# A change to a kernel

A Trainium2 kernel in raw Bass. Each change is traced through the code before it is run; then its result is given, and at the end why.

## The inputs

From the reference program:

~~~python
D_MODEL = 1024
BATCH = 1
SEQ = 256
DEPTH = 1
N_MEM = 256
D_MIX = D_MODEL
HEAD_DIM = 64
NSA_HEADS = 8
NSA_KV_HEADS = 2
NSA_WIDTH = NSA_HEADS * HEAD_DIM
NSA_KV_WIDTH = NSA_KV_HEADS * HEAD_DIM
CONV_WIDTH = D_MIX - NSA_WIDTH
CONV_K = 3
CMP_LEN = 32
CMP_STRIDE = 16
CMP_HIDDEN = 256
SEL_LEN = 64
N_SEL = 16
WINDOW = 512
Q_BLK = 128
ROPE_THETA = 10000.0
XATTN_HEADS = 4
XATTN_HEAD_DIM = D_MODEL // XATTN_HEADS
N_EXPERTS = 32
TOP_K = 4
D_FF = D_MODEL
SWIGLU_LIMIT = 7.0
SWIGLU_ALPHA = 1.702
MOE_BLK = 128
RMS_EPS = 1e-5
NEG_INF = -1e30
FORCED = 1e30
IN_SIZES = (NSA_WIDTH, NSA_KV_WIDTH, NSA_KV_WIDTH, NSA_KV_WIDTH, NSA_KV_WIDTH, NSA_KV_WIDTH, NSA_KV_WIDTH, 3 * NSA_HEADS, CONV_WIDTH, CONV_WIDTH, CONV_WIDTH)
IN_COLS = NSA_WIDTH + 6 * NSA_KV_WIDTH + 3 * NSA_HEADS + 3 * CONV_WIDTH
kernel_name = 'hymba_nsa_shortconv_moe_block'
~~~

The reference program's inputs, by name, type and shape:

~~~text
x: float32 [1, 256, 1024]
mem: float32 [1, 256, 1024]
positions: int32 [1, 256]
g_mix_norm: float32 [1, 1024]
w_mix_in: float32 [1, 1024, 2840]
cmp_pos_k: float32 [1, 32, 64]
cmp_pos_v: float32 [1, 32, 64]
cmp_w1_k: float32 [1, 2048, 256]
cmp_b1_k: float32 [1, 256]
cmp_w2_k: float32 [1, 256, 64]
cmp_w1_v: float32 [1, 2048, 256]
cmp_b1_v: float32 [1, 256]
cmp_w2_v: float32 [1, 256, 64]
conv_w: float32 [1, 3, 512]
g_nsa_out: float32 [1, 512]
g_conv_out: float32 [1, 512]
w_mix_out: float32 [1, 1024, 1024]
g_xattn_norm: float32 [1, 1024]
g_mem_norm: float32 [1, 1024]
w_xq: float32 [1, 1024, 1024]
w_xkv: float32 [1, 1024, 2048]
w_xo: float32 [1, 1024, 1024]
g_moe_norm: float32 [1, 1024]
w_router: float32 [1, 1024, 32]
b_router: float32 [1, 32]
w_gate_up: float32 [1, 32, 1024, 2048]
b_gate_up: float32 [1, 32, 2048]
w_down: float32 [1, 32, 1024, 1024]
b_down: float32 [1, 32, 1024]
g_final: float32 [1024]
~~~

## The kernel

This version passes the check below. Parts that the changes do not touch are left out, as marked.

~~~python
import math
import numpy as np
import concourse.bass as bass
from concourse import mybir
from contextlib import ExitStack
F32 = mybir.dt.float32
F32R = mybir.dt.float32r
BF16 = mybir.dt.bfloat16
I32 = mybir.dt.int32
ALU = mybir.AluOpType
ACT = mybir.ActivationFunctionType
AX = mybir.AxisListType.X
P = 128
BANK = 512
D = 1024
S = 256
T = S // P
KC = D // P
HD = 64
# ... lines 20 to 26 left out
XH, XD = 4, 256
E = 32
FF = 1024
LIM, ALPHA = 7.0, 1.702
SLOTS = 64
ROUNDS = S // SLOTS
RING = 11
FILLS = 6
GU_FILLS = 4
# ... lines 36 to 45 left out
    def link(ins, sem=None):
        sem = default if sem is None else sem
        key = id(sem)
        count[key] = count.get(key, 0) + 1
        ins.then_inc(sem, 1)
        eng.wait_ge(sem, count[key])
    return link
def trunk(nc, x, mem, positions, g_mix_norm, w_mix_in, cmp_pos_k, cmp_pos_v, cmp_w1_k, cmp_b1_k,
# ... lines 54 to 57 left out
    with ctx:
# ... lines 59 to 75 left out
        H = sb("H", [P, T, D])
# ... lines 77 to 81 left out
        XS = XM[:, 0:2048].rearrange("p (t n) -> p t n", t=T)
# ... lines 83 to 85 left out
        MV = mem_raw
        xtf, mtf = XMT[:, 0:2048], XMT[:, 2048:4096]
        XT = xtf.rearrange("p (k n) -> p k n", k=KC)
        ROW_AT = [(R, R_p, kc * ROWC) for kc in range(6)] + [(R, R_p, 22528), (A, A_p, ROWB * ROWC)]
# ... lines 90 to 115 left out
        eps = sb("eps", [P, 1])
        ss = sb("ss", [P, 4])
        rst = sb("rst", [P, 4])
# ... lines 119 to 122 left out
        turn = early_sb([P, T, 32])
# ... lines 124 to 162 left out
        def raw(u):
            base, at = unit_raw(u)
            return base[:, at:at + BANK]
        def low(u):
            base, at = unit_raw(u)
            return (R_p if base is R else A_p)[:, at:at + BANK]
        def high(u):
            if u >= UNITS_O:
                return QK_p[:, u % KC * BANK:(u % KC + 1) * BANK]
            if u >= UNITS:
                at = (12288, 4096)[u // KC - 7] + u % KC * BANK
# ... lines 174 to 212 left out
        U_FIRST = 2
# ... lines 214 to 223 left out
        sq_junk = [QK[:, 2048 + t * D:2048 + (t + 1) * D] for t in range(T)]
        P2T = xtf.rearrange("p (t h m n) -> p t h m n", t=T, h=XH, m=2)
        R_slot = [R[:, f * 4096:(f + 1) * 4096] for f in range(6)]
        ring = [R_slot[0], R_slot[2], R_slot[1], R_slot[3], A[:, 0:4096], XM[:, :], R_slot[4], QK[:, :], R_slot[5], XMT[:, :],
                MK[:, MOE_KEEP:MOE_KEEP + 4096]]
        BW = 2 * FF + D
        BD = BW // 4
        b_raw = convT[:].rearrange("p c n -> p (c n)")[:, 0:BD]
        b_dense = XMT[:, 2048:2048 + 3 * BD // 2].bitcast(BF16).rearrange("p (k n) -> p k n", k=3)
# ... lines 233 to 239 stand in the diff
        early_junk = convT[:].rearrange("p c n -> p (c n)")
        cvf = convT[:].rearrange("p c n -> p (c n)")
        xgT = cvf[:, 0:512].rearrange("p (m n) -> p m n", m=KC)
        selT = cvf[:, 512:768]
        selx = cvf[:, 768:896].rearrange("p (t n) -> p t n", t=T)
        ROW = ROUNDS * E
        keys = mkf[:, 0:T * ROW].rearrange("p (t c) -> p t c", t=T)
# ... lines 247 to 252 stand in the diff
        rtf = A[:, 7680:8192]
        rank = rtf[:, 0:SLOTS]
        lg = rtf[:, 64:128].rearrange("p (t e) -> p t e", t=T)
        gt = rtf[:, 128:192].rearrange("p (t e) -> p t e", t=T)
        eq = rtf[:, 192:256].rearrange("p (t e) -> p t e", t=T)
        cum = rtf[:, 256:320].rearrange("p (t e) -> p t e", t=T)
        gex = rtf[:, 320:384].rearrange("p (t e) -> p t e", t=T)
# ... lines 260 to 271 left out
        gfin = late[:, 0:D]
# ... lines 273 to 276 left out
        ps = ctx.enter_context(nc.psum_tensor("ps", [P, 8 * BANK], F32))
        def bank(i, n=1):
            return ps[:, i * BANK:(i + n) * BANK]
        G_BANK, U_BANK, O_BANK, X_BANK, Y_BANK = 0, 1, 2, 3, 4
# ... lines 281 to 297 left out
        dve_seq, act_seq = sem("dve_seq"), sem("act_seq")
# ... lines 299 to 327 left out
        freed = sem("freed")
        m_selx, m_selg, m_bsel, m_gath, m_xg = sem("m_selx"), sem("m_selg"), sem("m_bsel"), sem("m_gath"), sem("m_xg")
        m_gcl, m_swi, m_sg, m_h = sem("m_gcl"), sem("m_swi"), sem("m_sg"), sem("m_h")
        m_tr, m_hT, m_sgT, m_sTc, m_bias, m_o = (sem("m_tr"), sem("m_hT"), sem("m_sgT"), sem("m_sTc"), sem("m_bias"),
                                                 sem("m_o"))
        m_y, m_xr, m_xT = sem("m_y"), sem("m_xr"), sem("m_xT")
# ... lines 334 to 337 left out
        f_go = sem("f_go")
        f_root = sem("f_root")
        f_out = sem("f_out")
# ... lines 341 to 353 left out
        A_EXP, B_EXP = E - 2, E - 1
# ... lines 355 to 371 left out
        GU_A, GU_B, DN_A = FILLS * A_EXP + GU_FILLS, FILLS * A_EXP + 2 * GU_FILLS, FILLS * A_EXP + 2 * GU_FILLS + FILLS - GU_FILLS
        def spare_slot(j):
            return 6 + j % SPARE
        with nc.Block() as block:
            @block.sync
            def _(sp):
                for t in range(T):
                    sp.dma_start(H[:, t, :], x_v[:, t, :]).then_inc(ld_x[t], 16)
                for kc in range(KC):
                    base, _, at = ROW_AT[kc]
                    sp.dma_start(base[:, at:at + ROWC], w_mix_in[0, kc * P:(kc + 1) * P, 0:ROWC]).then_inc(ld_row[ROW_GROUP[kc][0]], 16)
# ... lines 383 to 405 left out
                sp.dma_start(w_xv, chunked(w_xkv[0, :, D:2 * D])).then_inc(ld_xv, 16)
# ... lines 407 to 409 left out
                sp.dma_start(w_a, chunked(w_xkv[0, :, 0:D])).then_inc(ld_xk, 16)
# ... lines 411 to 415 left out
                sp.dma_start(w_out[:, J:J + CC, :], chunked(w_mix_out[0, NSA:D, :])).then_inc(ld_out, 16)
# ... lines 417 to 420 left out
                for n in range(2):
                    sp.dma_start(w_o2[:, n], chunked(w_xo[0, :, n * BANK:(n + 1) * BANK])).then_inc(ld_o2, 16)
# ... lines 423 to 429 left out
                def fill_half(n, h):
# ... lines 431 to 438 left out
                    dst = ring[slot][:, 2048 * h:2048 * (h + 1)].rearrange("p (c n) -> p c n", c=c.stop - c.start)
                    sp.dma_start(dst, src[:, c, :]).then_inc(arrived[slot], 16)
                for n, (k, j) in enumerate(STREAM):
                    if n == FILLS * G_EXP + 2:
                        sp.wait_ge(dve_flg, 1)
                        more = sp.value_load(flg[0:1, 1:2], min_val=0, max_val=1)
                        with sp.If(more > 0):
                            with sp.Fori(0, ROUNDS - 1) as r:
                                on = sp.value_load(flg[0:1, bass.ds(r + 1, 1)], min_val=0, max_val=1)
                                with sp.If(on > 0):
                                    with sp.Fori(0, E) as e:
                                        for i in range(FILLS):
                                            sp.wait_ge(g_freed, r * (E * FILLS) + e * FILLS + i + 1)
                                            fill(bass.ds(e, 1), i, spare_slot(i)).then_inc(g_arr[i % SPARE], 16)
                            sp.wait_ge(g_done, 1)
                    if n == 2:
                        sp.wait_ge(pe_two, TWO["q", 1])
                        sp.dma_start(b_raw[:, 0:BANK], b_gate_up[0].rearrange("e (q n) -> (e q) n", q=4)).then_inc(ld_bias, 16)
                        sp.dma_start(b_raw[:, BANK:BD], b_down[0].rearrange("e (q n) -> (e q) n", q=4)).then_inc(ld_bias, 16)
                    if n == 5:
# ... lines 459 to 461 left out
                        for part in range(3):
                            rows = b_prt[part * E:(part + 1) * E, :]
                            sp.dma_start(rows[:, 0:2 * FF].rearrange("e (q n) -> e q n", q=4), b_dense[:, part, 0:BANK]).then_inc(ld_bias, 16)
                            sp.dma_start(rows[:, 2 * FF:BW].rearrange("e (q n) -> e q n", q=4), b_dense[:, part, BANK:BD]).then_inc(ld_bias, 16)
# ... lines 466 to 470 left out
                        fill(slice(1, 2), 4, ring_slot(1, 4)).then_inc(arrived[ring_slot(1, 4)], 16)
# ... lines 472 to 479 left out
                    if n in (RING, RING + GU_FILLS):
                        sp.wait_ge(pe_xo, 5 if n == RING else 6)
                        fill_half(n, 0)
                        sp.wait_ge(freed, n - RING + 1)
# ... lines 484 to 486 left out
                    if n >= RING:
                        sp.wait_ge(freed, n - RING + 1)
                    if n == FILLS * E - 1:
                        f = (j - GU_FILLS) * 4 * P
                        halves = w_down[0, k:k + 1, f:f + 4 * P, :].rearrange("o (p h c) n -> p h (o c n)", h=2, c=2)
                        sp.dma_start(ring[ring_slot(k, j)][:, 0:2 * D], halves[:, 0]).then_inc(arrived[ring_slot(k, j)], 16)
                        sp.dma_start(ring[ring_slot(k, j)][:, 2 * D:4 * D], halves[:, 1]).then_inc(ld_last, 16)
                    else:
# ... lines 495 to 503 stand in the diff
            def _(pool):
                link = links(pool, pool_seq)
                link(nc.gpsimd.memset(ident[:], 0.0))
                nc.gpsimd.affine_select(out=ident[:], in_=ident[:], compare_op=ALU.not_equal, fill=1.0, base=0,
                                        pattern=[[-1, P]], channel_multiplier=1).then_inc(pool_cst, 1)
                nc.gpsimd.memset(ones[:], 1.0).then_inc(pool_cst, 1)
                link(nc.gpsimd.memset(mask[:], 0.0))
                nc.gpsimd.affine_select(out=mask[:], in_=mask[:], compare_op=ALU.is_ge, fill=NEG, base=P,
                                        pattern=[[-1, S]], channel_multiplier=1).then_inc(pool_cst, 1)
# ... lines 513 to 526 left out
                def fold_squares(x):
                    link(nc.gpsimd.tensor_tensor(x[:, :, 0:2, :], x[:, :, 0:2, :], x[:, :, 2:4, :], ALU.add))
                    nc.gpsimd.tensor_tensor(x[:, :, 0, :], x[:, :, 0, :], x[:, :, 1, :], ALU.add).then_inc(pool_mix, 1)
# ... lines 530 to 544 left out
                link(nc.gpsimd.iota(iot.rearrange("p (s n) -> p s n", s=2), pattern=[[0, 2], [1, SLOTS]], base=0,
                                    channel_multiplier=0, allow_small_or_imprecise_dtypes=True), pool_moe)
                for part in range(3):
                    link(nc.gpsimd.iota(bdiff[part * E:(part + 1) * E], pattern=[[0, SLOTS]], base=0, channel_multiplier=1,
# ... lines 549 to 560 left out
            def _(act):
# ... lines 562 to 568 left out
                def x_high(b):
# ... lines 570 to 572 left out
                    for a in range(2):
                        c = 2 * b + a
                        nc.scalar.activation(x_hi[:, c, :], bank(3 + 4 * (b % 2))[:, a * S:(a + 1) * S], ACT.Copy,
                                             scale=gmx[:, c:c + 1]).then_inc(act_xhi, 1)
                def row_high(kc):
# ... lines 578 to 580 left out
                    base, _, at = ROW_AT[kc]
# ... lines 582 to 584 left out
                def unit_high(u):
# ... lines 586 to 602 left out
                    if UNITS <= u < UNITS_O:
                        nc.scalar.activation(high(u), raw(u), ACT.Copy, scale=prm[:, R_XA + kc:R_XA + kc + 1]).then_inc(act_uhi, 1)
                    else:
                        nc.scalar.copy(high(u), raw(u)).then_inc(act_uhi, 1)
# ... lines 607 to 614 left out
                for t in range(T):
                    act.wait_ge(ld_x[t], 16)
                    root(t, H[:, t, :], early_junk).then_inc(act_sqrt, 1)
# ... lines 618 to 631 left out
                def rows_out(t):
                    pr = bank(4 * t, 3)
                    nc.scalar.copy(kraw[:, t], pr[:, NSA:NSA + 768].rearrange("p (k n) -> p k n", k=3)[:, :, 0:P]).then_inc(act_rows, 1)
                    nc.scalar.activation(vrow[:, t, :, :], pr[:, 640:1408].rearrange("p (k n) -> p k n", k=3)[:, :, 0:P],
                                         ACT.Copy, scale=rst[:, t:t + 1]).then_inc(act_rows, 1)
# ... lines 637 to 650 left out
                for t in range(T):
                    nc.scalar.activation(u_sb[:, t, :], bank(UNIT_BANKS[1][t]), ACT.Copy, scale=rst[:, t:t + 1]).then_inc(act_cb, 1)
                    unit_high(19 + t)
                def mem_high(b):
                    act.wait_ge(pe_xmT, 4 + b + 1)
                    for a in range(2):
                        c = 2 * b + a
                        nc.scalar.activation(m_hi[:, c, :], bank((0, 4, 2, 6)[b])[:, a * S:(a + 1) * S], ACT.Copy,
                                             scale=prm[:, R_MEM + c:R_MEM + c + 1]).then_inc(act_xhi, 1)
                def taps_first(i):
# ... lines 661 to 664 left out
                    nc.scalar.activation(conv_y[:, i, :], uT, ACT.Copy, scale=prm[:, R_CW + 8 + i:R_CW + 8 + i + 1]).then_inc(act_cy, 1)
# ... lines 666 to 679 left out
                for t in range(T):
                    nc.scalar.activation(b_sb[:, t, :], bank(UNIT_BANKS[2][t]), ACT.Copy, scale=rst[:, t:t + 1]).then_inc(act_cb, 1)
                act.wait_ge(pe_cT, 1)
                nc.scalar.copy(qT[:, 0:2, :].rearrange("p a n -> p (a n)"), bank(0)).then_inc(act_qkT, 1)
                nc.scalar.copy(qT[:, 2:4, :].rearrange("p a n -> p (a n)"), bank(4)).then_inc(act_qkT, 1)
                nc.scalar.copy(kT.rearrange("p a n -> p (a n)"), bank(2)).then_inc(act_qkT, 1)
# ... lines 686 to 690 left out
                for c in range(CC):
                    nc.scalar.activation(mix_hi[1][:, c, :], conv_y[:, c, :], ACT.Copy,
                                         scale=prm[:, R_CNV + c:R_CNV + c + 1]).then_inc(act_thi, 1)
                def kv_out(i):
                    q, t = i // T, i % T
                    act.wait_ge(pe_unit, (q + 4) * KC)
                    dst = MV if q < 2 else k_rows
                    nc.scalar.activation(dst[:, t, (q % 2) * BANK:(q % 2 + 1) * BANK], bank(UNIT_BANKS[3 + q][t]), ACT.Copy,
                                         scale=rst[:, 2 + t:3 + t]).then_inc(act_kv, 1)
                def exps(n):
# ... lines 701 to 703 left out
                    for g in range(G):
                        for k in range(2):
                            nc.scalar.activation(Pb[:, n % 2, g, k, 0:nk], Pb[:, n % 2, g, k, 0:nk], ACT.Exp,
                                                 bias=nmx[:, n % 2, 2 * g + k:2 * g + k + 1],
                                                 accum_out=smx[:, n % 2, 2 * g + k:2 * g + k + 1]).then_inc(act_e, 1)
# ... lines 709 to 717 left out
                def hidden_out():
                    act.wait_ge(pe_hid, 1)
                    nc.scalar.copy(hid, bank(3)[:, 0:CHID]).then_inc(act_hid, 1)
                def hidden_exp():
                    act.wait_ge(dve_hx, 1)
                    nc.scalar.activation(hy, hy, ACT.Exp, scale=-2.0 * 0.7978845608028654).then_inc(act_hs, 1)
# ... lines 724 to 726 left out
                def cmp_out():
                    act.wait_ge(pe_hid, 5)
                    nc.scalar.copy(PTc, bank(3)).then_inc(act_ce, 1)
                def weight_high(i):
# ... lines 731 to 736 left out
                    nc.scalar.copy(wo_hi[:, c, :], w_out[:, c, :]).then_inc(act_whi, 1)
                def o_high(t):
                    act.wait_ge(pe_pv, t + 1)
                    o = bank(7 if t == 0 else 3).rearrange("p (j n) -> p j n", j=J)
                    for j in range(J):
                        nc.scalar.activation(mix_hi[0][:, j, t * P:(t + 1) * P], o[:, j, :], ACT.Copy,
                                             scale=prm[:, R_NSA + j:R_NSA + j + 1]).then_inc(act_thi, 1)
# ... lines 744 to 776 left out
                nc.scalar.activation(gsr[:, 0:2], bank(3)[:, 0:2], ACT.Sqrt, bias=eps[:], scale=1.0 / CONVW).then_inc(act_sst, 1)
# ... lines 778 to 785 left out
                nc.scalar.activation(gsr[:, 2:4], bank(2)[:, 0:2], ACT.Sqrt, bias=eps[:], scale=1.0 / NSA).then_inc(act_sst, 1)
                def second(what, t, b, dst, scale=None):
                    act.wait_ge(pe_two, TWO[what, t])
                    nc.scalar.activation(dst, bank(b), ACT.Copy, scale=1.0 if scale is None else scale).then_inc(act_two, 1)
                def split_high(what, t, dst):
                    act.wait_ge(pe_two, TWO[what, t])
                    for h in range(2):
                        nc.scalar.copy(dst[:, 4 * h:4 * h + 4, :], bank(4 * t + h).rearrange("p (c n) -> p c n", c=4)).then_inc(act_sp, 1)
                def second_gain(what, t, row):
                    act.wait_ge(pe_two, TWO[what, t])
                    for c in range(4, KC):
                        ins = nc.scalar.activation(h2T[:, c, t * P:(t + 1) * P], bank(4 * t + 1)[:, (c - 4) * P:(c - 3) * P],
                                                   ACT.Copy, scale=prm[:, row + c:row + c + 1])
                    ins.then_inc(act_two, 1)
# ... lines 800 to 803 left out
                for t in range(T):
                    act.wait_ge(dve_h1, T + t + 1)
                    root(t, H[:, t, :], sq_junk[t]).then_inc(act_rt, 1)
# ... lines 807 to 815 left out
                def exps2(t):
                    act.wait_ge(dve_m2, t + 1)
                    act.wait_ge(pe_two, TWO["qT", t])
                    for h in range(XH):
                        nc.scalar.activation(P2[:, t, h, :], bank(4 * t + 2, 2)[:, h * S:(h + 1) * S], ACT.Exp,
                                             bias=cnm[:, XH * t + h:XH * t + h + 1], scale=XD ** -0.5,
                                             accum_out=csm[:, XH * t + h:XH * t + h + 1]).then_inc(act_e2, 1)
                second("qT", 1, 5, last_half(qT2, 1))
                def pv_second(t):
                    act.wait_ge(pe_two, TWO["pv", t])
                    act.wait_ge(dve_sum2, t + 1)
                    for h in (2, 3):
                        ins = nc.scalar.activation(XS[:, t, h * XD:(h + 1) * XD], bank(4 * t + 3)[:, (h - 2) * XD:(h - 1) * XD],
                                                   ACT.Copy, scale=csm[:, XH * t + h:XH * t + h + 1])
                    ins.then_inc(act_two, 1)
                act.wait_ge(ld_bias, 16 * 2)
                nc.scalar.copy(b_dense[:, 0, :], b_raw).then_inc(act_part, 1)
# ... lines 833 to 845 left out
                nc.scalar.copy(b_dense[:, 2, :], b_raw).then_inc(act_part, 1)
# ... lines 847 to 852 left out
                for t in range(T):
                    act.wait_ge(dve_h2, 3 + t)
                    root(t, H[:, t, :], h2_junk).then_inc(act_rt, 1)
                    if t == 0:
                        second_gain("h2T", t, R_MOE)
                for t in range(T):
                    act.wait_ge(dve_ng, t + 1)
                    nc.scalar.activation(gex[:, t, :], lg[:, t, :], ACT.Exp, bias=gneg[:, t:t + 1]).then_inc(act_gx, 1)
                act.wait_ge(m_gath, 1)
                nc.scalar.copy(hmf, bank(X_BANK)).then_inc(m_xr, 1)
                def expert(k):
                    act.wait_ge(m_gcl, k + 1)
                    nc.scalar.activation(sgm, gcl, ACT.Sigmoid, scale=ALPHA).then_inc(m_sg, 1)
                    if k + 1 < E:
                        act.wait_ge(m_gath, k + 2)
                        nc.scalar.copy(hmf, bank(X_BANK)).then_inc(m_xr, 1)
                    act.wait_ge(m_tr, k + 1)
                    nc.scalar.copy(hmf, bank(O_BANK)).then_inc(m_hT, 1)
                    act.wait_ge(freed, FILLS * (k + 1))
                    nc.scalar.copy(orow, bank(O_BANK)).then_inc(m_o, 1)
# ... lines 873 to 876 left out
                with act.If(more > 0):
                    with act.Fori(0, ROUNDS - 1) as r:
                        on = act.value_load(flg[0:1, bass.ds(r + 1, 1)], min_val=0, max_val=1)
                        with act.If(on > 0):
                            with act.Fori(0, E) as e:
                                act.wait_ge(g_gath, r * (2 * E) + e * 2 + 1)
                                nc.scalar.copy(hmf, bank(X_BANK)).then_inc(g_sg, 1)
                                act.wait_ge(g_gcl, r * E + e + 1)
                                nc.scalar.activation(sgm, gcl, ACT.Sigmoid, scale=ALPHA).then_inc(g_sg, 1)
                                act.wait_ge(g_tr, r * E + e + 1)
                                nc.scalar.copy(hmf, bank(O_BANK)).then_inc(g_hT, 1)
                                act.wait_ge(g_freed, r * (E * FILLS) + e * FILLS + FILLS + SPARE)
                                nc.scalar.copy(orow, bank(O_BANK)).then_inc(g_o, 1)
                for k in range(G_EXP, A_EXP):
                    expert(k)
                act.wait_ge(m_gcl, A_EXP + 1)
                nc.scalar.activation(sgm, gcl, ACT.Sigmoid, scale=ALPHA).then_inc(m_sg, 1)
                act.wait_ge(m_gath, B_EXP + 1)
                nc.scalar.copy(hmf, bank(X_BANK)).then_inc(m_xr, 1)
                act.wait_ge(m_tr, A_EXP + 1)
                nc.scalar.copy(hmf, bank(O_BANK)).then_inc(m_hT, 1)
                act.wait_ge(m_gcl, B_EXP + 1)
                nc.scalar.activation(sgm, gcl, ACT.Sigmoid, scale=ALPHA).then_inc(m_sg, 1)
                link(nc.scalar.activation(rst[:, 2:3], eps[:], ACT.Sqrt))
# ... lines 901 to 914 stand in the diff
                link = links(dve, dve_seq)
                V.memset(eps[:], EPS).then_inc(dve_eps, 1)
                dve.wait_ge(pe_prm, 1)
                link(V.tensor_copy(gmx[:], bank(0)[:, 0:KC]), dve_prm)
                def x_low(b, half=range(2)):
                    for a in half:
                        c = 2 * b + a
                        dve.wait_ge(act_xhi, 2 * b + 2)
                        V.scalar_tensor_tensor(x_lo[:, c, :], bank(3 + 4 * (b % 2))[:, a * S:(a + 1) * S], gmx[:, c:c + 1],
                                               x_hi[:, c, :], ALU.mult, ALU.subtract).then_inc(dve_xlo, 1)
                def row_low(kc, cols=range(3)):
                    base, part, at = ROW_AT[kc]
                    for n in cols:
                        w = min(BANK, ROWC - n * BANK)
                        dve.wait_ge(act_rhi, 3 * kc + n + 1)
                        V.tensor_tensor(part[:, at + n * BANK:at + n * BANK + w], base[:, at + n * BANK:at + n * BANK + w],
                                        row_hi[kc % ROWB][:, n * BANK:n * BANK + w], ALU.subtract).then_inc(dve_rlo, 1)
# ... lines 932 to 954 left out
                link(V.tensor_scalar(turn[:], ang[:], 0.15915494309189535, None, ALU.mult))
                link(V.tensor_scalar(turn[:], turn[:], big, None, ALU.add))
                link(V.tensor_scalar(turn[:], turn[:], big, None, ALU.subtract))
# ... lines 958 to 982 left out
                def rope(a1, a2, o1, o2, t, n, shape, sem_last):
# ... lines 984 to 996 left out
                    link(V.tensor_tensor(o2, tmp(ra), tmp(rb), ALU.add), sem_last)
# ... lines 998 to 1055 left out
                def blocks(v):
                    dve.wait_ge(pool_cst, 6)
                    dve.wait_ge(pe_cT, v + 2)
                    for i in range(2):
                        rows = bank(6 - 2 * v)[i * HD:(i + 1) * HD, :].rearrange("p (g c m i) -> p g c m i", g=G, m=8, i=2)
                        for mh in range(2):
                            for g in range(G):
                                V.tensor_tensor(
                                    blk[i * HD:(i + 1) * HD, v, 8 * mh:8 * mh + 8, g * NCMP:(g + 1) * NCMP].rearrange("p m c -> p c m"),
                                    rows[:, g, mh:mh + NCMP, :, i],
                                    prm[i * HD:(i + 1) * HD, R_POS + 16 * v + 8 * mh:R_POS + 16 * v + 8 * mh + 8
                                        ].unsqueeze(1).to_broadcast([HD, NCMP, 8]), ALU.add).then_inc(dve_blk, 1)
# ... lines 1068 to 1312 left out
                def build_selg(dst, c, e):
                    for t in range(T):
                        yield V.tensor_scalar(dst[:, t, :], iot, keys[:, t, c], gtab[:, t, e], ALU.is_equal, ALU.mult)
# ... lines 1316 to 1318 left out
                def col(e):
                    return slice(e, e + 1)
# ... lines 1321 to 1344 left out
                def expert(k):
                    dve.wait_ge(freed, FILLS * k + GU_FILLS)
                    V.tensor_scalar(gcl, bank(G_BANK), LIM, None, ALU.min).then_inc(m_gcl, 1)
                    V.tensor_scalar(ucl, bank(U_BANK), LIM, -LIM, ALU.min, ALU.max).then_inc(m_swi, 1)
                    dve.wait_ge(m_gcl, k + 1)
                    dve.wait_ge(m_swi, 2 * k + 1)
                    V.scalar_tensor_tensor(ucl, ucl, 1.0, gcl, ALU.add, ALU.mult).then_inc(m_swi, 1)
                    dve.wait_ge(m_swi, 2 * k + 2)
                    dve.wait_ge(m_sg, k + 1)
                    V.tensor_tensor(ucl, ucl, sgm, ALU.mult).then_inc(m_h, 1)
# ... lines 1355 to 1357 left out
                    dve.wait_ge(m_sgT, k + 1)
                    V.tensor_copy(selT, bank(G_BANK)[:, 0:S]).then_inc(m_sTc, 1)
                    if k + 2 < E:
                        for ins in build_selx(selx, col(k + 2)):
                            ins.then_inc(m_selx, 1)
                    if k + 1 < E:
                        for ins in build_selg(selg, col(k + 1), col(k + 1)):
                            ins.then_inc(m_selg, 1)
                        dve.wait_ge(m_bias, k + 1)
                        V.tensor_scalar(bsel, bdiff, float(k + 1), None, ALU.is_equal).then_inc(m_bsel, 1)
# ... lines 1368 to 1370 left out
                with dve.If(more > 0):
                    dve.wait_ge(freed, FILLS * G_EXP)
                    dve.wait_ge(m_y, G_EXP)
# ... lines 1374 to 1376 left out
                    with dve.Fori(0, ROUNDS - 1) as r:
                        on = dve.value_load(flg[0:1, bass.ds(r + 1, 1)], min_val=0, max_val=1)
                        with dve.If(on > 0):
                            with dve.Fori(0, E) as e:
                                dve.wait_ge(g_y, r * E + e + 1)
                                for ins in build_selx(g_selx, bass.ds(r * E + e + E, 1)):
                                    ins.then_inc(g_sel, 1)
                                for ins in build_selg(g_selg, bass.ds(r * E + e + E, 1), bass.ds(e, 1)):
                                    ins.then_inc(g_sel, 1)
                                V.tensor_tensor(g_bsel, bdiff, lead[:, bass.ds(e, 1)].to_broadcast([96, SLOTS]),
                                                ALU.is_equal).then_inc(g_sel, 1)
                                dve.wait_ge(g_gath, r * (2 * E) + e * 2 + 2)
                                xg_out(g_xgT).then_inc(g_xg, 1)
                                dve.wait_ge(g_freed, r * (E * FILLS) + e * FILLS + GU_FILLS + SPARE)
                                V.tensor_scalar(gcl, bank(G_BANK), LIM, None, ALU.min).then_inc(g_gcl, 1)
                                V.tensor_scalar(ucl, bank(U_BANK), LIM, -LIM, ALU.min, ALU.max).then_inc(g_swi, 1)
                                dve.wait_ge(g_gcl, r * E + e + 1)
                                dve.wait_ge(g_swi, r * (2 * E) + e * 2 + 1)
                                V.scalar_tensor_tensor(ucl, ucl, 1.0, gcl, ALU.add, ALU.mult).then_inc(g_swi, 1)
                                dve.wait_ge(g_swi, r * (2 * E) + e * 2 + 2)
                                dve.wait_ge(g_sg, r * (2 * E) + e * 2 + 2)
                                V.tensor_tensor(ucl, ucl, sgm, ALU.mult).then_inc(g_h, 1)
                                dve.wait_ge(g_tr, r * E + e + 1)
                                V.tensor_copy(selT, bank(G_BANK)[:, 0:S]).then_inc(g_sTc, 1)
                for k in range(G_EXP, A_EXP):
                    expert(k)
                def swiglu(k):
                    V.tensor_scalar(gcl, bank(G_BANK), LIM, None, ALU.min).then_inc(m_gcl, 1)
                    V.tensor_scalar(ucl, bank(U_BANK), LIM, -LIM, ALU.min, ALU.max).then_inc(m_swi, 1)
                    dve.wait_ge(m_gcl, k + 1)
                    dve.wait_ge(m_swi, 2 * k + 1)
                    V.scalar_tensor_tensor(ucl, ucl, 1.0, gcl, ALU.add, ALU.mult).then_inc(m_swi, 1)
                    dve.wait_ge(m_swi, 2 * k + 2)
                    dve.wait_ge(m_sg, k + 1)
                    V.tensor_tensor(ucl, ucl, sgm, ALU.mult).then_inc(m_h, 1)
                dve.wait_ge(freed, GU_A)
                swiglu(A_EXP)
                dve.wait_ge(m_xT, B_EXP + 1)
# ... lines 1415 to 1436 stand in the diff
                def tr(dst, src):
                    k = src.shape[0]
                    return nc.tensor.transpose(dst, src, ident[0:k, 0:k])
                def keep_warm(n, b=0):
                    for _ in range(n):
                        mm(bank(b)[:, 0:P], ident[:], ident[:], start=True, stop=True)
                def x_transposes(b):
                    if b >= 2:
                        pe.wait_ge(dve_xlo, 2 * (b - 1))
                    for t in range(T):
                        pe.wait_ge(ld_x[t], 16)
                        for a in range(2):
                            c = 2 * b + a
                            last = tr(bank(3 + 4 * (b % 2))[:, a * S + t * P:a * S + (t + 1) * P], H[:, t, c * P:(c + 1) * P])
                    last.then_inc(pe_xmT, 1)
                def split_mm(o, hi, lo, whi, wlo, kc):
                    mm(o, hi, whi, start=(kc == 0), stop=False)
                    mm(o, lo, whi, start=False, stop=False)
                    return mm(o, hi, wlo, start=False, stop=(kc == KC - 1))
                def rows(kc):
                    pe.wait_ge(dve_xlo, kc + 1)
                    _, part, at = ROW_AT[kc]
                    for n, w in ((0, BANK), (1, BANK), (2, ROWC - 2 * BANK)):
                        pe.wait_ge(dve_rlo, 3 * kc + n + 1)
                        for t in range(T):
                            tok = slice(t * P, (t + 1) * P)
                            last = split_mm(bank(4 * t + n)[:, 0:w], x_hi[:, kc, tok], x_lo[:, kc, tok],
                                            row_hi[kc % ROWB][:, n * BANK:n * BANK + w], part[:, at + n * BANK:at + n * BANK + w], kc)
# ... lines 1465 to 1468 left out
                tr(bank(0)[:, 0:KC], gm_rows[:]).then_inc(pe_prm, 1)
# ... lines 1470 to 1623 left out
                def cmp_scores():
                    pe.wait_ge(dve_ckv, 2)
                    for t in range(T):
                        for j in range(J):
                            for g in range(G):
                                gp = slice(g * HD, (g + 1) * HD)
                                at = 384 + t * 60 + j * 15
# ... lines 1631 to 1680 left out
                at = [0, U_FIRST]
# ... lines 1682 to 1813 left out
                def router(t, chunks):
                    for kc in chunks:
                        last = mm(bank(4 * t + 2)[:, 0:E], h2T[:, kc, t * P:(t + 1) * P], w_late[:, kc, :],
                                  start=(kc == 0), stop=(kc == KC - 1))
                    return last
                def four_transposes(n, src):
                    for c in range(4 * n, 4 * n + 4):
                        last = tr(bank(4 + n)[:, (c % 4) * P:(c % 4 + 1) * P], src[:, c * P:(c + 1) * P])
# ... lines 1822 to 1824 left out
                eight_transposes("h2T", 0, H[:, 0, :])
                four_transposes(0, H[:, 1, :])
# ... lines 1827 to 1830 left out
                def y_start(t, cols=range(2)):
                    for n in cols:
                        mm(bank(Y_BANK + 2 * t + n), ident[:], H[:, t, n * BANK:(n + 1) * BANK], start=True, stop=False,
                           skip_group_check=True)
                pe.wait_ge(dve_h2, 4)
                four_transposes(1, H[:, 1, :])
# ... lines 1837 to 1843 left out
                mm(bank(3)[:, 0:E], tri, gt[:, 0, :], start=True, stop=True).then_inc(pe_cnt, 1)
                mm(bank(7)[:, 0:E], ones[:, 0:1].to_broadcast([P, P]), gt[:, 0, :], start=True, stop=False)
                pe.wait_ge(dve_g, 2)
                mm(bank(7)[:, 0:E], tri, gt[:, 1, :], start=False, stop=True).then_inc(pe_cnt, 1)
                for t in range(T):
                    last = mm(bank(2)[0:1, E:2 * E], ones[:, 0:1], gt[:, t, :], start=(t == 0), stop=(t == 1))
                last.then_inc(pe_cnt, 1)
                def gather(sel):
                    for t in range(T):
                        for s in range(2):
                            last = mm(bank(X_BANK)[s * SLOTS:(s + 1) * SLOTS, :], sel[:, t, :], H[:, t, s * BANK:(s + 1) * BANK],
                                      start=(t == 0), stop=(t == 1), skip_group_check=True)
                    return last
                def gather_transposes():
                    rows = hmf.rearrange("p (a n c) -> p a c n", a=2, c=2)
                    for a in range(2):
# ... lines 1860 to 1868 stand in the diff
                    for c in range(2):
                        for b, at in ((G_BANK, 0), (U_BANK, FF)):
                            for s in range(2):
                                last = mm(bank(b)[s * SLOTS:(s + 1) * SLOTS, :], xg[:, 4 * (j % 2) + 2 * c + j // 2, :],
                                          w[:, c * 2 * FF + at + s * BANK:c * 2 * FF + at + (s + 1) * BANK], start=False,
                                          stop=(j == 3 and c == 1), skip_group_check=True)
                        if c == 0 and half is not None:
                            last.then_inc(half, 1)
                    return last
# ... lines 1878 to 1884 stand in the diff
                h_split = ucl.rearrange("p (n c) -> p c n", c=4)
                def h_transposes(b=O_BANK):
                    for c in range(4):
                        last = tr(bank(b)[:, c * P:(c + 1) * P], h_split[:, c, :])
                    return last
                def sel_transposes(sel):
# ... lines 1891 to 1900 stand in the diff
                gather(selx).then_inc(m_gath, 1)
                pe.wait_ge(m_xr, 1)
                gather_transposes().then_inc(m_xT, 1)
                pe.wait_ge(ld_bias, 16 * (2 + 6))
                def scatter_rows(k):
                    pe.wait_ge(m_o, k)
                    pe.wait_ge(m_sTc, k)
                    scatter(0)
                    scatter(1).then_inc(m_y, 1)
                def expert(k):
                    pe.wait_ge(m_bsel, k + 1)
                    if k >= 1:
                        pe.wait_ge(m_sTc, k)
                    bias(G_BANK, 0, bsel)
                    pe.wait_ge(m_xg, k + 1)
                    bias(U_BANK, FF, bsel)
                    for j in range(GU_FILLS):
                        pe.wait_ge(arrived[ring_slot(k, j)], ring_at(k, j))
                        gate_up(j, xgT, ring[ring_slot(k, j)], pe_xo if (k, j) == (0, 0) else None).then_inc(freed, 1)
# ... lines 1920 to 1934 left out
                    pe.wait_ge(m_selg, T * (k + 1))
                    sel_transposes(selg).then_inc(m_sgT, 1)
                    pe.wait_ge(m_hT, k + 1)
                    bias(O_BANK, 2 * FF, bsel).then_inc(m_bias, 1)
                    for i in range(FILLS - GU_FILLS):
                        j = GU_FILLS + i
                        pe.wait_ge(arrived[ring_slot(k, j)], ring_at(k, j))
                        if (k, i) == (0, 0):
                            down(i, ring[ring_slot(k, j)], part=range(2)).then_inc(pe_xo, 1)
                            down(i, ring[ring_slot(k, j)], part=range(2, 4)).then_inc(freed, 1)
                        else:
                            down(i, ring[ring_slot(k, j)]).then_inc(freed, 1)
# ... lines 1947 to 1950 left out
                with pe.If(more > 0):
                    with pe.Fori(0, ROUNDS - 1) as r:
                        on = pe.value_load(flg[0:1, bass.ds(r + 1, 1)], min_val=0, max_val=1)
                        with pe.If(on > 0):
                            with pe.Fori(0, E) as e:
# ... lines 1956 to 1960 left out
                                bias(G_BANK, 0, g_bsel)
                                bias(U_BANK, FF, g_bsel)
# ... lines 1963 to 1968 left out
                                sel_transposes(g_selg).then_inc(g_tr, 1)
                                pe.wait_ge(g_hT, r * E + e + 1)
                                bias(O_BANK, 2 * FF, g_bsel)
                                for i in range(FILLS - GU_FILLS):
                                    j = GU_FILLS + i
                                    pe.wait_ge(g_arr[j % SPARE], r * (32 * E) + e * 32 + 16 * (j // SPARE + 1))
                                    down(i, ring[spare_slot(j)]).then_inc(g_freed, 1)
                                pe.wait_ge(g_o, r * E + e + 1)
                                pe.wait_ge(g_sTc, r * E + e + 1)
                                scatter(0)
                                scatter(1).then_inc(g_y, 1)
                    mm(bank(G_BANK)[:, 0:P], ident[:], ident[:], start=True, stop=True).then_inc(g_done, 1)
                for k in range(G_EXP, A_EXP):
                    expert(k)
# ... lines 1983 to 1989 stand in the diff
                    for j in range(GU_FILLS):
                        pe.wait_ge(arrived[ring_slot(k, j)], ring_at(k, j))
                        gate_up(j, xgT, ring[ring_slot(k, j)]).then_inc(freed, 1)
                def down_ready(k, i):
                    j = GU_FILLS + i
                    pe.wait_ge(arrived[ring_slot(k, j)], ring_at(k, j))
                    return ring[ring_slot(k, j)]
                gate_up_all(A_EXP)
                pe.wait_ge(m_selx, T * (B_EXP + 1))
                gather(selx).then_inc(m_gath, 1)
                pe.wait_ge(m_xr, B_EXP + 1)
                pe.wait_ge(m_swi, 2 * A_EXP + 1)
# ... lines 2002 to 2022 stand in the diff
                down(1, w_last, U_BANK, hT_b, range(2))
# ... lines 2024 to 2032 stand in the diff
        'b_gate_up', 'w_down', 'b_down', 'g_final']
def kernel(**inputs):
    import concourse.bacc as _bacc
    from concourse.bass_utils import run_bass_kernel_spmd as _run
    nc = _bacc.Bacc("TRN2", target_bir_lowering=False, num_devices=1)
    arrays, args = {}, []
    half = HD // 2
    freq = (10000.0 ** (-np.arange(half) / half)).astype(np.float32).reshape(1, half)
# ... lines 2041 to 2044 left out
    args.append(nc.dram_tensor("out_0", (1, S, D), F32, kind="ExternalOutput").ap())
# ... lines 2046 to 2048 left out
~~~

## The check

Each version is built for the chip and then run in the instruction-level simulator with its race detector on. The run must end, and the outputs must be finite and agree with the reference within bounds. A version can fail by a data race, a semaphore race, a deadlock, NaN or inf, wrong values, a read of memory that it has not written, or a refusal by the build. The simulator fills memory that was never written with NaN and refuses most reads of bytes that still belong to an earlier tile.

## Change 1, to the kernel above

~~~diff
--- before.py
+++ after.py
@@ -233,7 +233,7 @@
         b_prt = A[0:96, 4096:4096 + BW // 2].bitcast(BF16)
         gcl, ucl, sgm, hmf, orow = (A[:, 5632 + 512 * i:6144 + 512 * i] for i in range(5))
         hTm = hmf.rearrange("p (c n) -> p c n", c=4)
-        hT_b, selT_b, orow_b = sgm.rearrange("p (c n) -> p c n", c=4), gcl[:, 0:S], hmf
+        hT_b, selT_two, orow_two = sgm.rearrange("p (c n) -> p c n", c=4), [gcl[:, 0:S], gcl[:, S:2 * S]], [orow, hmf]
         junk = [A[:, 6144:7168], A[:, 6144:7168]]
         h2T = A[:, 5632:7680].rearrange("p (k n) -> p k n", k=KC)
         h2_junk = convT[:].rearrange("p c n -> p (c n)")[:, 384:896].bitcast(BF16)
@@ -247,6 +247,7 @@
         gtab = mkf[:, 256:320].rearrange("p (t c) -> p t c", t=T)
         selg = mkf[:, 320:576].rearrange("p (t n) -> p t n", t=T)
         iot = mkf[:, 576:704]
+        selg_ba = selT.rearrange("p (t n) -> p t n", t=T)
         bdiff = cvf[0:96, 896:960]
         bsel = cvf[0:96, 960:992].bitcast(BF16)
         lead = cvf[0:96, 992:992 + E]
@@ -495,9 +496,12 @@
                         fill(slice(k, k + 1), j, ring_slot(k, j)).then_inc(arrived[ring_slot(k, j)], 16)
                 sp.wait_ge(freed, FILLS * A_EXP + GU_FILLS + 2)
                 sp.dma_start(gfin, g_final.rearrange("(a n) -> a n", a=1).to_broadcast([P, D])).then_inc(ld_end, 16)
-                for i in range(2 * T):
-                    t, cols = i // 2, slice(i % 2 * BANK, (i % 2 + 1) * BANK)
-                    sp.wait_ge(f_out, i + 1)
+                for t, n in ((0, 1), (0, 0), (1, 1), (1, 0)):
+                    cols = slice(n * BANK, (n + 1) * BANK)
+                    if n == t:
+                        sp.wait_ge(f_go, 4 + t)
+                    else:
+                        sp.wait_ge(f_out, 2 * (t + 1))
                     sp.dma_start(out_v[:, t, cols], H[:, t, cols]).then_inc(st_out, 16)
                 sp.wait_ge(st_out, 16 * 2 * T)
             @block.gpsimd
@@ -901,14 +905,26 @@
                 act.wait_ge(m_tr, B_EXP + 1)
                 nc.scalar.copy(sgm, bank(X_BANK)).then_inc(m_hT, 1)
                 act.wait_ge(freed, DN_A)
-                nc.scalar.copy(orow, bank(O_BANK)).then_inc(m_o, 1)
+                nc.scalar.copy(orow_two[0][0:SLOTS, :], bank(O_BANK)[0:SLOTS, :]).then_inc(m_o, 1)
                 act.wait_ge(freed, FILLS * E)
-                nc.scalar.copy(orow_b, bank(U_BANK)).then_inc(m_o, 1)
-                for t in range(T):
-                    act.wait_ge(f_go, t + 1)
-                    link(nc.scalar.activation(junk[t], bank(Y_BANK + 2 * t, 2), ACT.Square, accum_out=ss[:, t:t + 1]))
-                    nc.scalar.activation(rst[:, t:t + 1], ss[:, t:t + 1], ACT.Sqrt, bias=eps[:], scale=1.0 / D
-                                         ).then_inc(f_root, 1)
+                nc.scalar.copy(orow_two[0][SLOTS:P, :], bank(U_BANK)[SLOTS:P, :]).then_inc(m_o, 1)
+                def squares(at, n, to):
+                    return nc.scalar.activation(junk[0][:, 0:n * BANK], bank(Y_BANK + at, n), ACT.Square, accum_out=ss[:, to:to + 1])
+                act.wait_ge(f_go, 1)
+                squares(0, 1, 0).then_inc(f_root, 1)
+                act.wait_ge(f_root, 1)
+                act.wait_ge(f_go, 2)
+                link(squares(1, 1, 2))
+                act.wait_ge(f_out, 1)
+                nc.scalar.activation(rst[:, 0:1], ss[:, 2:3], ACT.Sqrt, bias=ss[:, 0:1], scale=1.0 / D).then_inc(f_root, 1)
+                act.wait_ge(f_go, 3)
+                squares(2, 2, 1).then_inc(f_root, 1)
+                act.wait_ge(f_root, 3)
+                nc.scalar.activation(rst[:, 1:2], ss[:, 1:2], ACT.Sqrt, bias=eps[:], scale=1.0 / D).then_inc(f_root, 1)
+                act.wait_ge(f_out, 2)
+                nc.scalar.activation(H[:, 0, 0:BANK], H[:, 0, 0:BANK], ACT.Copy, scale=rst[:, 0:1]).then_inc(f_go, 1)
+                act.wait_ge(f_out, 3)
+                nc.scalar.activation(H[:, 1, BANK:D], H[:, 1, BANK:D], ACT.Copy, scale=rst[:, 1:2]).then_inc(f_go, 1)
             @block.vector
             def _(dve):
                 V = nc.vector
@@ -1415,22 +1431,31 @@
                 xg_out(xgT).then_inc(m_xg, 1)
                 dve.wait_ge(m_bias, A_EXP + 1)
                 V.tensor_scalar(bsel, bdiff, float(B_EXP), None, ALU.is_equal).then_inc(m_bsel, 1)
-                dve.wait_ge(m_sgT, A_EXP + 1)
-                V.tensor_copy(selT, bank(G_BANK)[:, 0:S]).then_inc(m_sTc, 1)
-                for ins in build_selg(selg, col(B_EXP), col(B_EXP)):
-                    ins.then_inc(m_selg, 1)
+                dve.wait_ge(m_y, A_EXP)
+                for t in range(T):
+                    for dst, at, e in ((selg, SLOTS, B_EXP), (selg_ba, 0, B_EXP), (selg_ba, SLOTS, A_EXP)):
+                        V.tensor_scalar(dst[:, t, at:at + SLOTS], iot[:, 0:SLOTS], keys[:, t, col(e)], gtab[:, t, col(e)],
+                                        ALU.is_equal, ALU.mult).then_inc(m_selg, 1)
                 dve.wait_ge(freed, GU_B)
                 swiglu(B_EXP)
-                dve.wait_ge(m_sgT, B_EXP + 1)
-                V.tensor_copy(selT_b, bank(G_BANK)[:, 0:S]).then_inc(m_sTc, 1)
+                dve.wait_ge(m_sgT, B_EXP)
+                V.tensor_copy(gcl, bank(G_BANK)).then_inc(m_sTc, 1)
+                dve.wait_ge(freed, DN_A)
+                V.tensor_copy(orow_two[1][SLOTS:P, :], bank(O_BANK)[SLOTS:P, :]).then_inc(m_sTc, 1)
+                dve.wait_ge(freed, FILLS * E)
+                V.tensor_copy(orow_two[1][0:SLOTS, :], bank(U_BANK)[0:SLOTS, :]).then_inc(m_sTc, 1)
                 dve.wait_ge(ld_end, 16)
-                for t in range(T):
-                    dve.wait_ge(f_root, t + 1)
-                    link(V.reciprocal(rst[:, t:t + 1], rst[:, t:t + 1]))
-                    for n in range(2):
-                        cols = slice(n * BANK, (n + 1) * BANK)
-                        V.scalar_tensor_tensor(H[:, t, cols], bank(Y_BANK + 2 * t + n), rst[:, t:t + 1], gfin[:, cols],
-                                               ALU.mult, ALU.mult).then_inc(f_out, 1)
+                dve.wait_ge(f_root, 1)
+                link(V.tensor_scalar(ss[:, 0:1], ss[:, 0:1], 1.0 / D, eps[:], ALU.mult, ALU.add), f_out)
+                link(V.tensor_tensor(H[:, 0, 0:BANK], bank(Y_BANK), gfin[:, 0:BANK], ALU.mult))
+                dve.wait_ge(f_root, 2)
+                link(V.reciprocal(rst[:, 0:1], rst[:, 0:1]))
+                link(V.scalar_tensor_tensor(H[:, 0, BANK:D], bank(Y_BANK + 1), rst[:, 0:1], gfin[:, BANK:D], ALU.mult, ALU.mult), f_out)
+                dve.wait_ge(f_root, 3)
+                link(V.tensor_tensor(H[:, 1, BANK:D], bank(Y_BANK + 3), gfin[:, BANK:D], ALU.mult))
+                dve.wait_ge(f_root, 4)
+                link(V.reciprocal(rst[:, 1:2], rst[:, 1:2]), f_out)
+                link(V.scalar_tensor_tensor(H[:, 1, 0:BANK], bank(Y_BANK + 2), rst[:, 1:2], gfin[:, 0:BANK], ALU.mult, ALU.mult), f_out)
             @block.tensor
             def _(pe):
                 mm = nc.tensor.matmul
@@ -1860,9 +1885,10 @@
                         for c in range(2):
                             last = tr(bank(U_BANK)[:, (2 * a + c) * P:(2 * a + c + 1) * P], rows[:, a, c, :])
                     return last
-                def bias(b, at, which):
+                def bias(b, at, which, turn=0):
                     for s in range(2):
-                        last = mm(bank(b)[s * SLOTS:(s + 1) * SLOTS, :], which, b_prt[:, at + s * BANK:at + (s + 1) * BANK],
+                        half = s ^ turn
+                        last = mm(bank(b)[half * SLOTS:(half + 1) * SLOTS, :], which, b_prt[:, at + s * BANK:at + (s + 1) * BANK],
                                   start=True, stop=False, skip_group_check=True)
                     return last
                 def gate_up(j, xg, w, half=None):
@@ -1878,7 +1904,8 @@
                 def down(i, w, o=O_BANK, h=hTm, part=range(4)):
                     for c in part:
                         for s in range(2):
-                            last = mm(bank(o)[s * SLOTS:(s + 1) * SLOTS, :], h[:, c, i * SLOTS:(i + 1) * SLOTS],
+                            half = s if o == O_BANK else 1 - s
+                            last = mm(bank(o)[half * SLOTS:(half + 1) * SLOTS, :], h[:, c, i * SLOTS:(i + 1) * SLOTS],
                                       w[:, c * D + s * BANK:c * D + (s + 1) * BANK], start=False,
                                       stop=(i == 1 and c == 3), skip_group_check=True)
                     return last
@@ -1891,10 +1918,17 @@
                     for t in range(T):
                         last = tr(bank(G_BANK)[:, t * P:(t + 1) * P], sel[:, t, :])
                     return last
-                def scatter(t, selT=selT, orow=orow):
+                def scatter(t):
                     for s in range(2):
                         last = mm(bank(Y_BANK + 2 * t + s), selT[s * SLOTS:(s + 1) * SLOTS, t * P:(t + 1) * P],
                                   orow[s * SLOTS:(s + 1) * SLOTS, :], start=False, stop=False, skip_group_check=True)
+                    return last
+                def scatter_two(t):
+                    for s in range(2):
+                        last = mm(bank(Y_BANK + 2 * t + s), selT_two[s][:, t * P:(t + 1) * P], orow_two[s], start=False, stop=False,
+                                  skip_group_check=True)
+                        if s == 0 and t == 0:
+                            last.then_inc(f_go, 1)
                     return last
                 keep_warm(2)
                 pe.wait_ge(m_selx, T)
@@ -1983,7 +2017,10 @@
                 scatter_rows(A_EXP)
                 def gate_up_all(k):
                     pe.wait_ge(m_bsel, k + 1)
-                    pe.wait_ge(m_sTc, k)
+                    if k == A_EXP:
+                        pe.wait_ge(m_sTc, A_EXP)
+                    else:
+                        pe.wait_ge(m_gcl, A_EXP + 1)
                     bias(G_BANK, 0, bsel)
                     pe.wait_ge(m_xg, k + 1)
                     bias(U_BANK, FF, bsel)
@@ -2002,21 +2039,19 @@
                 gather_transposes().then_inc(m_xT, 1)
                 pe.wait_ge(m_h, A_EXP + 1)
                 h_transposes().then_inc(m_tr, 1)
-                pe.wait_ge(m_selg, T * (A_EXP + 1))
-                sel_transposes(selg).then_inc(m_sgT, 1)
                 pe.wait_ge(m_hT, A_EXP + 1)
                 bias(O_BANK, 2 * FF, bsel).then_inc(m_bias, 1)
                 gate_up_all(B_EXP)
                 down(0, down_ready(A_EXP, 0)).then_inc(freed, 1)
                 pe.wait_ge(m_h, B_EXP + 1)
                 h_transposes(X_BANK).then_inc(m_tr, 1)
-                pe.wait_ge(m_selg, T * (B_EXP + 1))
-                sel_transposes(selg).then_inc(m_sgT, 1)
-                bias(U_BANK, 2 * FF, bsel).then_inc(m_bias, 1)
+                pe.wait_ge(m_selg, T * (A_EXP + 1) + 3 * T)
+                for s, sel in ((0, selg), (1, selg_ba)):
+                    for t in range(T):
+                        last = tr(bank(G_BANK)[:, (2 * s + t) * P:(2 * s + t + 1) * P], sel[:, t, :])
+                last.then_inc(m_sgT, 1)
+                bias(U_BANK, 2 * FF, bsel, 1).then_inc(m_bias, 1)
                 down(1, down_ready(A_EXP, 1)).then_inc(freed, 1)
-                pe.wait_ge(m_o, B_EXP)
-                scatter(0)
-                scatter(1).then_inc(m_y, 1)
                 pe.wait_ge(m_hT, B_EXP + 1)
                 down(0, down_ready(B_EXP, 0), U_BANK, hT_b).then_inc(freed, 1)
                 w_last = down_ready(B_EXP, 1)
@@ -2024,9 +2059,9 @@
                 pe.wait_ge(ld_last, 16)
                 down(1, w_last, U_BANK, hT_b, range(2, 4)).then_inc(freed, 1)
                 pe.wait_ge(m_o, E)
-                pe.wait_ge(m_sTc, E)
+                pe.wait_ge(m_sTc, A_EXP + 3)
                 for t in range(T):
-                    scatter(t, selT_b, orow_b).then_inc(f_go, 1)
+                    scatter_two(t).then_inc(f_go, 1)
 _INS = ['x', 'mem', 'positions', 'g_mix_norm', 'w_mix_in', 'cmp_pos_k', 'cmp_pos_v', 'cmp_w1_k', 'cmp_b1_k',
         'cmp_w2_k', 'cmp_w1_v', 'cmp_b1_v', 'cmp_w2_v', 'conv_w', 'g_nsa_out', 'g_conv_out', 'w_mix_out',
         'g_xattn_norm', 'g_mem_norm', 'w_xq', 'w_xkv', 'w_xo', 'g_moe_norm', 'w_router', 'b_router', 'w_gate_up',
~~~

### Trace

1. Hunks in order.
- Names: `selT_two` is the two halves of `gcl`, and `orow_two` is `[orow, hmf]`.
- `selg_ba` is a view of `selT` (`cvf[:, 512:768]`).
- SP: store order (0,1),(0,0),(1,1),(1,0), waiting on `f_out` 2 and 4 and `f_go` 4 and 5.
- ACT tail: half-partition copies into `orow`, then squares, roots and two scalings with `f_root`, `f_out`, `f_go`.
- DVE tail: six `m_selg` builds, the `gcl` copy, two half copies into `hmf`, and the new norm.
- PE: `bias(..., turn)`, swapped halves in `down` for U_BANK, `scatter_two`, a changed wait in `gate_up_all`, four packed transposes, and the middle scatter removed.

2. Row layout. `down` to O_BANK puts output columns 0:512 (s=0) in partitions 0:64 and 512:1024 in 64:128. For U_BANK, `half = 1 - s`, so expert B's columns 0:512 sit in 64:128. `bias(U_BANK, 2 * FF, bsel, 1)` uses `s ^ 1`, the same swap. `orow_two[0]` is O_BANK 0:64 (A, low columns) plus U_BANK 64:128 (B, low columns). `orow_two[1]` is U_BANK 0:64 (B, high) plus O_BANK 64:128 (A, high). Each holds one column half of both experts.

3. Selector layout. `iot` repeats 0..63 twice, so `selg` already holds A in both halves from `expert(29)`, which builds `col(30)`. The new builds put B in `selg` 64:128, B in `selg_ba` 0:64 and A in `selg_ba` 64:128. Transposed, `selT_two[0]` is A then B, and `selT_two[1]` is B then A. Both match step 2 row for row. Four 128-column transposes fill bank 0, and `V.tensor_copy(gcl, bank(G_BANK))` takes all 512 columns. `scatter_two` contracts 128 written rows.

4. `m_selg` counts: one initial build plus experts 0..29 gives 2·31 = 62, and six more give 68. PE waits `T * (A_EXP + 1) + 3 * T` = 62 + 6 = 68. It can only be met by all of them.

5. Is `selT` free when `selg_ba` is written? Its last reader is `scatter_rows(A_EXP)`, which increments `m_y`. The scatter of expert k-1 carries one increment, so the one for expert 29 makes 30. DVE waits `m_y` >= 30. The calls inside `expert` are left out, but `dve.wait_ge(m_y, G_EXP)` counts one per expert as well. The old transposes of `selg` precede that scatter on PE, whose matmuls complete in order.

6. Could the `selg` upper half written for A collide with its rewrite on DVE, now that no PE transpose stands between? After the A build, DVE writes `bsel` with `m_bsel` 31. PE needs that in `gate_up_all(30)`, and DVE then waits `freed` GU_A. ScalarE and VectorE are strict FIFO, and the kernel relies on a last increment covering earlier ones (`second_gain` on ACT). The A build is therefore complete before the rewrite.

7. G_BANK for expert B: `gate_up_all(31)` now waits `m_gcl` 31, which is A's read of bank 0. No `selT` copy comes out of bank 0 between A and B any more, so the dropped `m_sTc` wait protects nothing. U_BANK is guarded by `m_swi` 61 and `m_xg` 32. The late transposes into bank 0 follow `m_h` 32, which follows B's `gcl` read. `bias(U_BANK...)` follows the same wait.

8. `gcl` overwritten by the packed selectors: its readers are the ACT sigmoid (`m_sg` 32, awaited in `swiglu(31)`) and the DVE product (`m_swi` 64, awaited there). It is free.

9. `hmf` holds A's transposed h, read by both A downs. `freed` runs GU_A = 184, GU_B = 188, then 189, 190 = DN_A, 191, 192. DVE writes `hmf` 64:128 after 190 and 0:64 after 192. `orow` was last read by `scatter_rows(30)`, before 190. Both copies are closed by `freed`.

10. ACT reads O_BANK 0:64 while DVE may read O_BANK 64:128, and later U_BANK with halves exchanged. Is that a bank collision? The Trainium skill's PSUM page puts the conflict at bank × 32-partition quadrant, and accesses in different quadrants of one bank were measured clean. Partitions 0:64 and 64:128 share none. PE writes U_BANK only up to 192, and both U_BANK reads come after that.

11. Completion counts: `m_sTc` is 30 from experts, then 31, 32, 33; PE waits `A_EXP + 3` = 33. `m_o` goes to 31 and 32; PE waits 32. `m_sgT` has 30 and one more; DVE waits `B_EXP` = 31. `m_bias` 31 comes after the O_BANK bias, as DVE's `A_EXP + 1` wants.

12. Cycle check. DVE builds selectors before `swiglu(31)`, right after its wait for `m_y` 30. PE reaches `m_h` 32, transposes, `m_sgT`, and 190. ACT makes `m_hT` 32 before its wait on 190. PE does 191 and 192, both copiers finish, and PE scatters. No wait points backwards.

13. `f_go`: `scatter_two(0)` increments on bank 4's matmul (1) and bank 5's (2), and `scatter_two(1)` on bank 7's (3). ACT squares bank 4 while PE writes 5, then bank 5 while PE writes 6 and 7, then 6 and 7 after 3. ACT's own increments 4 and 5 come after its wait for 3, so no wait has two possible sources.

14. Norm of row tile 0: `ss0` is the first half's sum; DVE makes `ss0/D + eps` and raises `f_out` 1. ACT computes `Sqrt(ss2/D + ss0)`, `f_root` 2. DVE reads bank 4 after `f_root` 1, when ACT is on bank 5. It reads bank 5 after `f_root` 2, which follows `link(squares(1, 1, 2))`. Tile 1 uses banks 6 and 7 after `f_root` 3, when ACT is finished with them.

15. `junk[0]` is `A[:, 6144:7168]`, that is `ucl` and `sgm`. The scatter still running reads `gcl` (5632:6144), `hmf` (7168:7680) and `orow` (7680:8192), disjoint. `sgm` was last read by down(B), before `f_go` 1. Successive squares are separated by the `f_root` 1 wait and a link.

16. Output halves. `H[:, 0, 0:BANK]` is written under a link before `f_out` 2; `rst0` is inverted under a link too. ACT scales it after `f_out` 2 and raises `f_go` 4. `H[:, 1, BANK:D]` and the reciprocal precede `f_out` 3, then `f_go` 5. SP stores (0,1) at `f_out` 2, (0,0) at `f_go` 4, (1,1) at 5, (1,0) at `f_out` 4. Every DVE `f_out` increment uses `link`, with counts 1 to 4. PE's last read of `H` was the B gather, long before.

17. Operands: `tensor_scalar` with an immediate and a `[P, 1]` `eps` scalar is two scalar operands of an ordinary kind. No DVE instruction takes two PSUM tensors. `turn` in `bias` only shadows a name locally.

18. No fault was found. The riskiest new access is the split read of O_BANK and U_BANK by ACT and DVE, closed by the 0:64 and 64:128 slices. Next is `selg_ba` over `selT`, closed by `dve.wait_ge(m_y, A_EXP)`. The forecast is a pass; the remaining risk is a checker coarser than the quadrant rule.

Verdict before the run: it passes the check (chance of passing: 83 in 100).

### Result

The version passed the check. It also gave the right result on a Trainium2 chip.

## Why change 1 passed

A near version failed with a data race:

~~~text
PsumBankConflict: PSUM bank conflict (core 0): Activation READ(ps) and the earlier DVE READ(ps) both use PSUM bank 5, partitions 0-31, and nothing orders them: the earlier instruction is DVE instruction #739 and engine Activation is only synchronized with DVE instructions through #738.
Prior Instruction I-3179 : DVE TensorTensor wait:S[f_go]>=1 out=[dt.float32@H_set+512:[[2048, 128], [1, 512]]] in=[dt.float32@ps_set+2560:[[4096, 128], [1, 512]], dt.float32@XMT_set+512:[[4096, 128], [1, 512]]] op=AluOpType.mult  update:S[dve_seq]++1
[cut]
~~~

From that version to this one (the hunks that bear on the fault; 2 others are left out):

~~~diff
--- before.py
+++ after.py
@@ -909,11 +909,21 @@
                 act.wait_ge(freed, FILLS * E)
                 nc.scalar.copy(orow_two[0][SLOTS:P, :], bank(U_BANK)[SLOTS:P, :]).then_inc(m_o, 1)
-                for t in range(T):
-                    act.wait_ge(f_go, t + 1)
-                    link(nc.scalar.activation(junk[t], bank(Y_BANK + 2 * t, 2), ACT.Square, accum_out=ss[:, t:t + 1]))
-                    nc.scalar.activation(rst[:, t:t + 1], ss[:, t:t + 1], ACT.Sqrt, bias=eps[:], scale=1.0 / D
-                                         ).then_inc(f_root, 1)
-                act.wait_ge(f_root, T + 1)
-                nc.scalar.activation(H[:, T - 1, BANK:D], H[:, T - 1, BANK:D], ACT.Copy, scale=rst[:, T - 1:T]).then_inc(f_go, 1)
+                def squares(at, n, to):
+                    return nc.scalar.activation(junk[0][:, 0:n * BANK], bank(Y_BANK + at, n), ACT.Square, accum_out=ss[:, to:to + 1])
+                act.wait_ge(f_go, 1)
+                squares(0, 1, 0).then_inc(f_root, 1)
+                act.wait_ge(f_root, 1)
+                act.wait_ge(f_go, 2)
+                link(squares(1, 1, 2))
+                act.wait_ge(f_out, 1)
+                nc.scalar.activation(rst[:, 0:1], ss[:, 2:3], ACT.Sqrt, bias=ss[:, 0:1], scale=1.0 / D).then_inc(f_root, 1)
+                act.wait_ge(f_go, 3)
+                squares(2, 2, 1).then_inc(f_root, 1)
+                act.wait_ge(f_root, 3)
+                nc.scalar.activation(rst[:, 1:2], ss[:, 1:2], ACT.Sqrt, bias=eps[:], scale=1.0 / D).then_inc(f_root, 1)
+                act.wait_ge(f_out, 2)
+                nc.scalar.activation(H[:, 0, 0:BANK], H[:, 0, 0:BANK], ACT.Copy, scale=rst[:, 0:1]).then_inc(f_go, 1)
+                act.wait_ge(f_out, 3)
+                nc.scalar.activation(H[:, 1, BANK:D], H[:, 1, BANK:D], ACT.Copy, scale=rst[:, 1:2]).then_inc(f_go, 1)
             @block.vector
             def _(dve):
@@ -1436,17 +1446,15 @@
                 V.tensor_copy(orow_two[1][0:SLOTS, :], bank(U_BANK)[0:SLOTS, :]).then_inc(m_sTc, 1)
                 dve.wait_ge(ld_end, 16)
-                for t in range(T):
-                    dve.wait_ge(f_go, t + 1)
-                    for n in (1, 0):
-                        cols = slice(n * BANK, (n + 1) * BANK)
-                        link(V.tensor_tensor(H[:, t, cols], bank(Y_BANK + 2 * t + n), gfin[:, cols], ALU.mult))
                 dve.wait_ge(f_root, 1)
+                link(V.tensor_scalar(ss[:, 0:1], ss[:, 0:1], 1.0 / D, eps[:], ALU.mult, ALU.add), f_out)
+                link(V.tensor_tensor(H[:, 0, 0:BANK], bank(Y_BANK), gfin[:, 0:BANK], ALU.mult))
+                dve.wait_ge(f_root, 2)
                 link(V.reciprocal(rst[:, 0:1], rst[:, 0:1]))
-                for n in range(2):
-                    cols = slice(n * BANK, (n + 1) * BANK)
-                    V.tensor_scalar(H[:, 0, cols], H[:, 0, cols], rst[:, 0:1], None, ALU.mult).then_inc(f_out, 1)
-                dve.wait_ge(f_root, 2)
-                link(V.reciprocal(rst[:, 1:2], rst[:, 1:2]), f_root)
-                V.tensor_scalar(H[:, 1, 0:BANK], H[:, 1, 0:BANK], rst[:, 1:2], None, ALU.mult).then_inc(f_out, 1)
+                link(V.scalar_tensor_tensor(H[:, 0, BANK:D], bank(Y_BANK + 1), rst[:, 0:1], gfin[:, BANK:D], ALU.mult, ALU.mult), f_out)
+                dve.wait_ge(f_root, 3)
+                link(V.tensor_tensor(H[:, 1, BANK:D], bank(Y_BANK + 3), gfin[:, BANK:D], ALU.mult))
+                dve.wait_ge(f_root, 4)
+                link(V.reciprocal(rst[:, 1:2], rst[:, 1:2]), f_out)
+                link(V.scalar_tensor_tensor(H[:, 1, 0:BANK], bank(Y_BANK + 2), rst[:, 1:2], gfin[:, 0:BANK], ALU.mult, ALU.mult), f_out)
             @block.tensor
             def _(pe):
~~~

It could most easily have broken in the closing norm, where ScalarE squares banks 4 to 7 and VectorE multiplies the same banks by `gfin`. The PSUM skill page counts two reads by different engines in one bank and quadrant as a collision, so these reads need an order.

In the near version both engines were released by the same event. ACT waited `f_go` and squared `bank(Y_BANK + 2 * t, 2)`. DVE waited `dve.wait_ge(f_go, t + 1)` and began with n = 1. The message names that DVE read: wait `f_go` >= 1, `ps_set+2560`, which is 5 · 512, bank 5, output `H_set+512`. Activation read bank 5 too and knew DVE only through #738. The Activation instruction is not printed; likely it is the two-bank Square.

Here DVE follows ACT bank by bank. Bank 4 is read after `f_root` 1, on `squares(0, 1, 0)`. Bank 5 is read after `dve.wait_ge(f_root, 2)`; ACT gives that increment only after `link(squares(1, 1, 2))`. Banks 6 and 7 are read after `f_root` 3, on `squares(2, 2, 1)`. The chip run gave the right result; the near version on a chip: not run.

The trace in hindsight. The forecast was right. Step 14 decided it: it places each DVE read of banks 4 to 7 behind the ACT square of that bank, the order that the near version lacked. Step 10 closes the other shared banks by separate quadrants. Recounted: `m_selg` 62 + 6 = 68, `freed` 184, 188, 190, 192, `m_sTc` 33, `f_go` 1 to 3 from PE and 4, 5 from ACT. Step 18 ranked the O_BANK and U_BANK split and `selg_ba` as riskiest, while the near version broke in the norm. Step 18's open doubt, a checker coarser than the quadrant rule, is settled by the pass. Step 5 leaned partly on scatter calls in lines left out.

To carry over. When a change splits a final norm over ScalarE and VectorE, list every read of each PSUM bank by both engines and find the semaphore that puts one after the other. Two engines released by the same matmul increment are unordered, and read against read in one bank and quadrant still conflicts.
